# Moving the spill, value, gate and mixed-output stores to the Activation DMA queue, with two of them issued one step late

A Trainium2 kernel in Tile, reviewed for correctness before it was run.

## The reference

~~~python
import math
import jax, jax.numpy as jnp
from jax import lax
import numpy as np
D_MODEL = 1024
BATCH = 1
SEQ = 1024
DEPTH = 1
CHUNK = 64
Q_BLOCK = 128
D_MIX = D_MODEL
DIFF_HEADS = 4
DIFF_QK_DIM = 64
DIFF_V_DIM = 2 * DIFF_QK_DIM
DIFF_WIDTH = DIFF_HEADS * DIFF_V_DIM
MLA_HEADS = 4
MLA_Q_RANK = 256
MLA_KV_RANK = 128
MLA_NOPE_DIM = 128
MLA_ROPE_DIM = 64
MLA_QK_DIM = MLA_NOPE_DIM + MLA_ROPE_DIM
MLA_V_DIM = 128
MLA_WIDTH = MLA_HEADS * MLA_V_DIM
ROPE_THETA = 10000.0
REL_BUCKETS = 32
REL_MAX_DIST = 128
RMS_EPS = 1e-6
NEG_INF = -1e30
COL_DIFF_Q = DIFF_HEADS * 2 * DIFF_QK_DIM
COL_DIFF_K = DIFF_HEADS * 2 * DIFF_QK_DIM
COL_DIFF_V = DIFF_WIDTH
COL_MLA_CQ = MLA_Q_RANK
COL_MLA_CKV = MLA_KV_RANK
COL_MLA_KR = MLA_ROPE_DIM
COL_GATE = D_MIX
IN_COLS = COL_DIFF_Q + COL_DIFF_K + COL_DIFF_V + COL_MLA_CQ + COL_MLA_CKV + COL_MLA_KR + COL_GATE
kernel_name = "hybrid_diffattn_mla_parallel_heads"
def _rms_norm(x, g):
    xf = x.astype(jnp.float32)
    y = xf * lax.rsqrt(jnp.mean(xf * xf, axis=-1, keepdims=True) + RMS_EPS)
    return (y * g.astype(jnp.float32)).astype(x.dtype)
def _rope(x, cos, sin):
    x1, x2 = jnp.split(x, 2, axis=-1)
    return jnp.concatenate([x1 * cos - x2 * sin, x2 * cos + x1 * sin], axis=-1).astype(x.dtype)
def _t5_bucket(rel):
    nb = REL_BUCKETS // 2
    max_exact = nb // 2
    ret = jnp.where(rel > 0, nb, 0)
    n = jnp.abs(rel)
    nf = jnp.maximum(n, 1).astype(jnp.float32)
    large = max_exact + (jnp.log(nf / max_exact) / math.log(REL_MAX_DIST / max_exact)
                         * (nb - max_exact)).astype(jnp.int32)
    large = jnp.minimum(large, nb - 1)
    return ret + jnp.where(n < max_exact, n, large)
def setup_inputs(seed: int = 0) -> dict:
    key = jax.random.key(seed)
    ks = jax.random.split(key, 24)
    f32 = jnp.float32
    nrm = lambda k, shape, s: jax.random.normal(k, shape, f32) * s
    gain = lambda k, shape: 1.0 + 0.1 * jax.random.normal(k, shape, f32)
    x = jax.random.normal(ks[0], (BATCH, SEQ, D_MODEL), f32)
    c = jax.random.normal(ks[1], (BATCH, D_MODEL), f32)
    offset = jax.random.randint(ks[2], (BATCH, 1), 0, 1024, dtype=jnp.int32) * CHUNK
    positions = (offset + jnp.arange(SEQ, dtype=jnp.int32)[None, :]).astype(jnp.int32)
    return {
        "x": x,
        "c": c,
        "positions": positions,
        "rel_bias": nrm(ks[3], (REL_BUCKETS, DIFF_HEADS), 0.5),
        "ada_w": nrm(ks[4], (DEPTH, D_MODEL, 3 * D_MODEL), 0.5 * D_MODEL ** -0.5),
        "ada_b": nrm(ks[5], (DEPTH, 3 * D_MODEL), 0.02),
        "norm_g": gain(ks[6], (DEPTH, D_MODEL)),
        "w_in": nrm(ks[7], (DEPTH, D_MODEL, IN_COLS), D_MODEL ** -0.5),
        "diff_q_norm": gain(ks[8], (DEPTH, DIFF_QK_DIM)),
        "diff_k_norm": gain(ks[9], (DEPTH, DIFF_QK_DIM)),
        "diff_lambda": nrm(ks[10], (DEPTH, 4, DIFF_QK_DIM), 0.1),
        "diff_sub_norm": gain(ks[11], (DEPTH, DIFF_V_DIM)),
        "mla_q_a_norm": gain(ks[12], (DEPTH, MLA_Q_RANK)),
        "mla_kv_a_norm": gain(ks[13], (DEPTH, MLA_KV_RANK)),
        "w_uq": nrm(ks[14], (DEPTH, MLA_Q_RANK, MLA_HEADS * MLA_QK_DIM), MLA_Q_RANK ** -0.5),
        "w_uk": nrm(ks[15], (DEPTH, MLA_KV_RANK, MLA_HEADS * MLA_NOPE_DIM), MLA_KV_RANK ** -0.5),
        "w_uv": nrm(ks[16], (DEPTH, MLA_KV_RANK, MLA_HEADS * MLA_V_DIM), MLA_KV_RANK ** -0.5),
        "mla_q_norm": gain(ks[17], (DEPTH, MLA_QK_DIM)),
        "mla_k_norm": gain(ks[18], (DEPTH, MLA_QK_DIM)),
        "w_out": nrm(ks[19], (DEPTH, D_MIX, D_MODEL), D_MIX ** -0.5),
    }
def _layer(x, c, positions, rel_bias, layer_idx, ada_w, ada_b, norm_g, w_in,
           diff_q_norm, diff_k_norm, diff_lambda, diff_sub_norm,
           mla_q_a_norm, mla_kv_a_norm, w_uq, w_uk, w_uv, mla_q_norm, mla_k_norm, w_out):
    B, S, _ = x.shape
    mod = jax.nn.silu(c) @ ada_w + ada_b
    shift, scale, gate = jnp.split(mod, 3, axis=-1)
    h = _rms_norm(x, norm_g) * (1.0 + scale[:, None, :]) + shift[:, None, :]
    proj = h @ w_in
    cuts = np.cumsum([COL_DIFF_Q, COL_DIFF_K, COL_DIFF_V, COL_MLA_CQ, COL_MLA_CKV, COL_MLA_KR])
    dq, dk, dv, cq, ckv, kr, g = jnp.split(proj, [int(v) for v in cuts], axis=-1)
    dq = _rms_norm(dq.reshape(B, S, DIFF_HEADS, 2, DIFF_QK_DIM), diff_q_norm)
    dk = _rms_norm(dk.reshape(B, S, DIFF_HEADS, 2, DIFF_QK_DIM), diff_k_norm)
    dv = dv.reshape(B, S, DIFF_HEADS, DIFF_V_DIM)
    lam_init = 0.8 - 0.6 * math.exp(-0.3 * (layer_idx - 1))
    lam_f = diff_lambda.astype(jnp.float32)
    lam = (jnp.exp(jnp.sum(lam_f[0] * lam_f[1])) - jnp.exp(jnp.sum(lam_f[2] * lam_f[3]))
           + lam_init)
    half = MLA_ROPE_DIM // 2
    inv_freq = ROPE_THETA ** (-jnp.arange(half, dtype=jnp.float32) / half)
    ang = positions.astype(jnp.float32)[:, :, None] * inv_freq
    cos, sin = jnp.cos(ang), jnp.sin(ang)
    q_m = (_rms_norm(cq, mla_q_a_norm) @ w_uq).reshape(B, S, MLA_HEADS, MLA_QK_DIM)
    q_nope, q_pe = q_m[..., :MLA_NOPE_DIM], q_m[..., MLA_NOPE_DIM:]
    q_pe = _rope(q_pe, cos[:, :, None, :], sin[:, :, None, :])
    ckv_n = _rms_norm(ckv, mla_kv_a_norm)
    k_nope = (ckv_n @ w_uk).reshape(B, S, MLA_HEADS, MLA_NOPE_DIM)
    v_m = (ckv_n @ w_uv).reshape(B, S, MLA_HEADS, MLA_V_DIM)
    k_pe = jnp.broadcast_to(_rope(kr, cos, sin)[:, :, None, :], (B, S, MLA_HEADS, MLA_ROPE_DIM))
    q_m = _rms_norm(jnp.concatenate([q_nope, q_pe], axis=-1), mla_q_norm)
    k_m = _rms_norm(jnp.concatenate([k_nope, k_pe], axis=-1), mla_k_norm)
    key_chunk = positions // CHUNK
    diff_scale = DIFF_QK_DIM ** -0.5
    mla_scale = MLA_QK_DIM ** -0.5
    def attend_block(i):
        q0 = i * Q_BLOCK
        qpos = lax.dynamic_slice_in_dim(positions, q0, Q_BLOCK, axis=1)
        allowed = key_chunk[:, None, :] <= (qpos // CHUNK)[:, :, None]
        bucket = _t5_bucket(positions[:, None, :] - qpos[:, :, None])
        bias = jnp.transpose(rel_bias[bucket], (0, 3, 1, 2)).astype(jnp.float32)
        dq_b = lax.dynamic_slice_in_dim(dq, q0, Q_BLOCK, axis=1)
        logit_d = jnp.einsum('bqhcd,bkhcd->bchqk', dq_b, dk).astype(jnp.float32) * diff_scale
        logit_d = jnp.where(allowed[:, None, None], logit_d + bias[:, None], NEG_INF)
        p_d = jax.nn.softmax(logit_d, axis=-1)
        attn_d = p_d[:, 0] - lam * p_d[:, 1]
        o_d = jnp.einsum('bhqk,bkhd->bqhd', attn_d.astype(dv.dtype), dv)
        o_d = _rms_norm(o_d, diff_sub_norm) * (1.0 - lam_init)
        q_b = lax.dynamic_slice_in_dim(q_m, q0, Q_BLOCK, axis=1)
        logit_m = jnp.einsum('bqhd,bkhd->bhqk', q_b, k_m).astype(jnp.float32) * mla_scale
        logit_m = jnp.where(allowed[:, None], logit_m, NEG_INF)
        p_m = jax.nn.softmax(logit_m, axis=-1)
        o_m = jnp.einsum('bhqk,bkhd->bqhd', p_m.astype(v_m.dtype), v_m)
        return jnp.concatenate([o_d.reshape(B, Q_BLOCK, DIFF_WIDTH),
                                o_m.reshape(B, Q_BLOCK, MLA_WIDTH)], axis=-1)
    n_blocks = S // Q_BLOCK
    mixed = lax.map(attend_block, jnp.arange(n_blocks, dtype=jnp.int32))
    mixed = jnp.transpose(mixed, (1, 0, 2, 3)).reshape(B, S, D_MIX)
    out = (mixed * jax.nn.silu(g)) @ w_out
    return x + gate[:, None, :] * out
def reference(x, c, positions, rel_bias, ada_w, ada_b, norm_g, w_in, diff_q_norm, diff_k_norm,
              diff_lambda, diff_sub_norm, mla_q_a_norm, mla_kv_a_norm, w_uq, w_uk, w_uv,
              mla_q_norm, mla_k_norm, w_out):
    for l in range(DEPTH):
        x = _layer(x, c, positions, rel_bias, l + 1, ada_w[l], ada_b[l], norm_g[l], w_in[l],
                   diff_q_norm[l], diff_k_norm[l], diff_lambda[l], diff_sub_norm[l],
                   mla_q_a_norm[l], mla_kv_a_norm[l], w_uq[l], w_uk[l], w_uv[l],
                   mla_q_norm[l], mla_k_norm[l], w_out[l])
    return x
_drawn_inputs = setup_inputs
def setup_inputs(seed=0):
    import zlib
    import numpy as np
    out = dict(_drawn_inputs(seed))
    spreads = {}
    factors = {'rel_bias': 3.541,
     'ada_b': 5.018,
     'norm_g': 4.028,
     'diff_q_norm': 8.0,
     'diff_k_norm': 8.0,
     'diff_lambda': 8.0,
     'diff_sub_norm': 4.566,
     'mla_q_a_norm': 8.0,
     'mla_kv_a_norm': 8.0,
     'w_uq': 4.119,
     'w_uk': 4.461,
     'mla_q_norm': 8.0,
     'mla_k_norm': 8.0}
    for name, (base, spread) in spreads.items():
        noise = np.random.default_rng([zlib.crc32(name.encode()), seed]).standard_normal(out[name].shape)
        drawn = base * np.exp(spread * noise) if base else spread * noise
        out[name] = __import__('jax').numpy.asarray(drawn.astype(out[name].dtype))
    for name, factor in factors.items():
        out[name] = (out[name] * factor).astype(out[name].dtype)
    return out
~~~

## The kernel before

This version passed the check below.

Parts that the change does not touch are left out, as marked.

~~~python
import math
from contextlib import ExitStack
import concourse.bass as bass
import concourse.tile as tile
from concourse import mybir
from concourse.masks import make_identity
F32 = mybir.dt.float32
F32R = mybir.dt.float32r
I32 = mybir.dt.int32
AF = mybir.ActivationFunctionType
ALU = mybir.AluOpType
AX = mybir.AxisListType
PSUM = bass.MemoryType.PSUM
DRAM = bass.MemoryType.DRAM
P = 128
S = 1024
D = 1024
NT = S // P
KT = D // P
EPS = 1e-6
BIG = 2.0 ** 100
MAGIC = 12582912.0
THRESH = (1, 2, 3, 4, 5, 6, 7, 8, 12, 16, 23, 32, 46, 64, 91)
LAM_INIT = 0.8 - 0.6 * math.exp(-0.3 * 0)
CQ, CKV = 256, 128
COL_DQ, COL_DK, COL_DV, COL_MLA, COL_G = 0, 512, 1024, 1536, 1984
INV_2PI_LIMBS = 6
W1 = 7
MID = 4
BANKS = {"a": 2, "b": 3, "c": 2, "t": 1}
GMIN = -88.0
FIRST = "acactc"
FILL = (1, 1, 1, 1, 1, 1, 1, 1, 1, 1, 0, 0)
STAGES = {"st": 2, "mst": 3}
EVAC = 300
WRAW = 5
W_LONG, W_ALL = 3, 8
PARTIAL = 2
ORDER = (12, 13, 14, 16, 15, 17, 18, 19)
M0_LOAD = 10
BIAS_AT = 4
BIAS_BUFS = 2
GAINS = 4
class Fused:
# ... lines 45 to 50 left out
    def pool(self, ctx, name, bufs=1, **kw):
        return ctx.enter_context(self.tc.tile_pool(name=self.pre + name, bufs=bufs, **kw))
# ... lines 53 to 57 left out
    def rstd(self, out, ss, scale, pool, tag="rs"):
        a, v = self.nc.scalar.activation, self.nc.vector
        n = out.shape[1]
        x = pool.tile([P, 8], F32, name="rsx", tag=f"{tag}vx", bufs=6)[:, :n]
        t = pool.tile([P, 8], F32, name="rst", tag=f"{tag}vt", bufs=6)[:, :n]
        a(t, ss, AF.Ln, bias=self.eps_t, scale=scale)
        a(t, t, AF.Exp, scale=-0.5)
        v.tensor_scalar(x, ss, -0.5 * scale, -0.5 * EPS, op0=ALU.mult, op1=ALU.add)
        if n == 1:
            v.scalar_tensor_tensor(x, t, x, t, op0=ALU.mult, op1=ALU.mult)
# ... lines 68 to 73 left out
    def constants(self):
        nc, i = self.nc, self.i
        c = self.c = self.pool(self.ctx, "const")
        self.eps_t = c.tile([P, 1], F32, name="eps_t")
        nc.vector.memset(self.eps_t, EPS)
        self.ident_r, self.ones_r = (c.tile([P, P], F32R, name=n) for n in ("ident_r", "ones_r"))
# ... lines 80 to 91 left out
    def scratch(self, tag):
        return self.tmp.tile([P, 512], F32, name="scr", tag=tag, bufs=STAGES[tag])
    def load_gains(self, t):
# ... lines 95 to 98 left out
        self.load_rows(d, t[0:6, 768:896], srcs)
        for j, src in enumerate((i["diff_q_norm"], i["diff_k_norm"], i["mla_q_norm"][:, P:], i["mla_k_norm"][:, P:])):
            d(t[:, 64 * j : 64 * j + 64], src.to_broadcast([P, 64]))
        d(t[:, 256:512], i["diff_lambda"].rearrange("o f n -> o (f n)").to_broadcast([P, 256]))
    def gain_products(self):
        nc, c, t = self.nc, self.c, self.gains
        v = nc.vector
        self.gd = c.tile([P, 64], F32, name="gd")
        self.gm = c.tile([P, 64], F32, name="gm")
        cols = c.tile([P, 6], F32, name="cols2")
        self.mqa, self.mkva, self.gsub, self.gmc = cols[:, 0:2], cols[:, 2:3], cols[:, 3:4], cols[:, 4:5]
        self.nlam = c.tile([P, 1], F32, name="nlam")
# ... lines 111 to 126 left out
    def rope_tables(self):
        nc, i, c = self.nc, self.i, self.c
        v = nc.vector
        self.cc = self.tmp.tile([P, NT, 64], F32, name="cc")
        self.sc = self.tmp.tile([P, NT, 64], F32, name="sc")
        parts = [t[:, h * 256 : h * 256 + 256] for t in [self.scratch(tag) for tag in ("mst", "mst", "mst", "st")] for h in range(2)]
        raw = parts.pop()
        posi, posf, inv = raw[:, 0:NT].bitcast(I32), raw[:, NT : 2 * NT], raw[:, 2 * NT : 2 * NT + 32]
        nc.gpsimd.dma_start(posi, i["positions"].rearrange("o (t p) -> p (o t)", p=P))
        nc.gpsimd.dma_start(inv, i["cst"][:, 640:672])
        v.tensor_copy(posf, posi)
        buf = lambda: parts.pop().rearrange("p (t n) -> p t n", t=NT)
        ang = buf()
        v.tensor_tensor(
# ... lines 141 to 145 left out
        def reduce_turns(t):
            v.tensor_scalar(n, t, MAGIC, None, op0=ALU.add)
            v.tensor_scalar(n, n, -MAGIC, None, op0=ALU.add)
            v.tensor_tensor(t, t, n, op=ALU.subtract)
        if not self.general:
            v.tensor_scalar(n, ang, 1.0 / (2.0 * math.pi), MAGIC, op0=ALU.mult, op1=ALU.add)
            v.tensor_scalar(n, n, -MAGIC, None, op0=ALU.add)
# ... lines 153 to 201 left out
    def prologue(self):
# ... lines 203 to 208 left out
        self.sg_d = spill.tile([8, P, S], F32, name="sg_d")
        self.gate_d = spill.tile([1, D], F32, name="gate_d")
        self.vec_d = spill.tile([2, 4, 512], F32, name="vec_d")
        self.bias_d = spill.tile([2, 4, P, 256], F32, name="bias_d")
        self.md_d = spill.tile([2, 4, P, S], F32, name="md_d")
        self.dk_d, self.dq_d = (spill.tile([8, P, S], F32, name=f"d{n}_d") for n in "kq")
        self.mkp_d, self.mqp_d = (spill.tile([4, P, S], F32, name=f"mp{n}_d") for n in "kq")
        self.mk_d, self.mq_d = (spill.tile([4, P, S], F32, name=f"m{n}_d") for n in "kq")
        self.dv_d, self.mv_d = (spill.tile([4, P, NT, P], F32, name=f"{n}v_d") for n in "dm")
        hp = self.pool(self.hctx, "h")
        xp = self.pool(xctx, "x", side="right")
        ident = xp.tile([P, P], F32, name="ident")
# ... lines 221 to 223 left out
        self.hTh = hp.tile([P, KT, S], F32R, name="hTh")
        xT = [[hp.tile([P, 512], F32, name="xTk", tag="hl", bufs=2 * KT) for _ in range(KT)] for _ in range(2)]
# ... lines 226 to 236 left out
        def load_x(s):
            xt = xp.tile([P, D], F32, name="xt", tag="xt", bufs=NT)
            nc.sync.dma_start(xt, x[:, s, :])
            xs.append(xt)
        def load_ada(k):
            t = xp.tile([P, KT, 2, P], F32, name="ada", tag="ada", bufs=4)
# ... lines 243 to 249 left out
        cols = c.tile([P, 24], F32, name="cols")
        rows = [xp.tile([n, P], F32, name=f"rows{n}") for n in (KT, 3 * KT)]
# ... lines 252 to 254 left out
        sc = self.silu_c = c.tile([P, KT], F32, name="silu_c")
        scz = xp.tile([P, KT, 32], F32, name="scz")
        v.memset(scz, 0.0)
        def silu_columns():
            c_col = c.tile([P, KT], F32, name="c_col")
            self.columns(c_col, rows[0])
            a.activation(sc, c_col, AF.Exp, scale=-1.0)
            v.tensor_scalar(sc, sc, 1.0, None, op0=ALU.add)
            v.reciprocal(sc, sc)
            v.tensor_tensor(sc, sc, c_col, op=ALU.mult)
            v.tensor_copy(scz[:, :, 0], sc)
        ss = c.tile([P, NT], F32, name="ssx")
        rs = c.tile([P, NT], F32, name="rsx")
        self.ab = c.tile([P, KT, 2], F32, name="ab_mod")
        gs = {}
        def gemv(k):
            t = pt.tile([P, 512], F32, name="gv", tag="t", bufs=1)
# ... lines 272 to 274 left out
            gs[k] = xp.tile([P, 2, P], F32, name="gemv", tag="gemv", bufs=2)
            a.copy(gs[k].rearrange("p h n -> p (h n)"), t[:, 0:256])
        def modulation(k):
            g = gs.pop(k)
            m = pt.tile([P, 512], F32, name="mod", tag="t", bufs=1)
            for h in range(2):
# ... lines 281 to 285 left out
        def squares(s):
            if s % 2:
                v.tensor_tensor_reduce(
                    out=junk[1], in0=xs[s], in1=xs[s], scale=1.0, scalar=0.0, op0=ALU.mult, op1=ALU.add, accum_out=ss[:, s : s + 1]
                )
            else:
# ... lines 292 to 301 left out
        def bank_for(tag):
            return pt.tile([P, 512], F32, name="xT", tag=tag, bufs=BANKS[tag])
# ... lines 304 to 310 left out
        def modulated(b, k, src=None):
            h32 = xp.tile([P, 512], F32, name="h32", tag="h32", bufs=3)
            sl = slice(512 * b, 512 * b + 512)
            scale, shift = self.ab[:, k, 0:1], self.ab[:, k, 1:2]
            v.scalar_tensor_tensor(h32, xT[b][k] if src is None else src, scale, rbc[b], op0=ALU.mult, op1=ALU.mult)
            a.activation(self.hTh[:, k, sl], h32, AF.Identity, bias=shift)
            self.hTl[b].append(hp.tile([P, 512], F32R, name="hTl", tag="hl", bufs=2 * KT))
            v.scalar_tensor_tensor(self.hTl[b][k], h32, shift, self.hTh[:, k, sl].bitcast(F32), op0=ALU.add, op1=ALU.subtract)
        acc = {}
        def step(k, tiles, between={}):
            n = unit[2]
            hi, lo = unit[0][k], unit[1][k]
            for m, s in enumerate(tiles):
                if m in between:
                    between[m]()
                if k == 0:
                    tag = "aaccbbb"[s]
                    acc[s] = pt.tile([P, 512], F32, name="u1", tag=tag, bufs=BANKS[tag])
                x = self.hTh[:, k, s * P : s * P + P]
                nc.tensor.matmul(acc[s][:, :n], x, hi, start=k == 0, stop=False)
                nc.tensor.matmul(acc[s][:, :n], x, lo, start=False, stop=False)
            for m, s in enumerate(tiles):
                if m + len(tiles) in between:
                    between[m + len(tiles)]()
# ... lines 335 to 347 left out
        E = mybir.EngineType
        junk = [xp.tile([P, D], F32, name="junk", tag=f"junk{x}") for x in range(2)]
        rows_r = xp.tile([P, 4, P], F32, name="rows_r")
        rbc = [xp.tile([P, 512], F32, name=f"rbc{b}") for b in range(2)]
        split = lambda k: self.split_rows(unit, raws.pop(k), True)
        with self.tc.manual_schedule(engines={E.PE, E.DVE, E.Activation, E.Pool}):
            banks = [bank_for(t) for t in "aaccbb"]
# ... lines 355 to 444 left out
    def bank(self, tag, name):
        return self.pt.tile([P, 512], F32, name=name, tag=tag, bufs=BANKS[tag])
    def fetch_rows(self, col, k, n):
        w = self.i["w_in"][0].rearrange("(k p) n -> p k n", p=P)
        raw = self.wp.tile([P, 512], F32, name="wraw", tag="wraw", bufs=WRAW)[:, :n]
        self.nc.sync.dma_start(raw, w[:, k, col : col + n])
        return raw
    def weight_pair(self):
        pool, bufs = (self.wp, W_LONG) if self.wn % W_ALL < W_LONG else (self.w2, W_ALL - W_LONG)
        self.wn += 1
        return [pool.tile([P, 512], F32R, name=f"w{x}", tag=f"w{x}", bufs=bufs) for x in "hl"]
# ... lines 456 to 472 left out
    def evac_qk(self, ps, s, dst, gain):
        nc, v, tmp = self.nc, self.nc.vector, self.tmp
        sq = tmp.tile([P, 512], F32, name="sq", tag="sq", bufs=2)
        nc.scalar.activation(sq, ps, AF.Square)
        ss = tmp.tile([P, 8], F32, name="ss", tag="ss", bufs=6)
        v.tensor_reduce(ss, sq.rearrange("p (g n) -> p g n", g=8), axis=AX.X, op=ALU.add)
        r = tmp.tile([P, 8], F32, name="r", tag="r", bufs=6)
        self.rstd(r, ss, 1.0 / 64, tmp)
        x = tmp.tile([P, 8, 64], F32, name="xn", tag="xn", bufs=2)
# ... lines 482 to 484 left out
        xx = tmp.tile([P, 8, 2, 64], F32R, name="xx", tag="xx", bufs=2)
        nc.scalar.copy(xx[:, :, 0], x)
        v.tensor_tensor(xx[:, :, 1], x, xx[:, :, 0].bitcast(F32), op=ALU.subtract)
        def transpose():
            for b in range(2):
                t = self.pt.tile([P, 4, P], F32R, name="kt", tag="t", bufs=1)
                for j in range(4):
                    nc.tensor.transpose(t[:, j, :], xx[:, 4 * b + j].rearrange("p x n -> p (x n)"), self.ident_r)
                self.spill(dst, 4 * b, s, t, a=b == 0)
        return transpose
    def spill(self, dst, h0, s, t, a=True, scale=None, tag="st"):
        nc = self.nc
        st = self.tmp.tile([P, 4, P], F32, name="st", tag=tag, bufs=STAGES[tag])
        src = t.bitcast(F32)
        if scale is not None:
            nc.scalar.activation(st, src, AF.Identity, scale=scale)
        elif a:
            nc.scalar.copy(st, src)
        else:
            nc.vector.tensor_copy(st, src)
        nc.sync.dma_start(dst[h0 : h0 + 4].rearrange("h p t -> p h t")[:, :, s * P : s * P + P], st)
    def evac_v(self, t, s, dst, a):
        st = self.tmp.tile([P, 512], F32, name="vst", tag="vst", bufs=2)
        if a:
            self.nc.scalar.copy(st, t)
        else:
            self.nc.vector.tensor_copy(st, t)
        self.nc.sync.dma_start(dst.rearrange("h p s n -> p h s n")[:, :, s, :], st.rearrange("p (h n) -> p h n", h=4))
    def mla_evac(self, t, s):
        lat = self.lat[s] = self.tmp.tile([P, 448], F32, name="lat", tag="lat", bufs=NT)
        if s % 2 == 0:
            self.nc.scalar.copy(lat, t[:, 0:448])
        else:
            self.nc.vector.tensor_copy(lat, t[:, 0:448])
    def mla_latent(self, s):
        v, a, tmp, lat = self.nc.vector, self.nc.scalar, self.tmp, self.lat[s]
        sq = tmp.tile([P, 512], F32, name="sq", tag="sq", bufs=2)
        ss = tmp.tile([P, 8], F32, name="ss", tag="ss", bufs=6)
        r = tmp.tile([P, 8], F32, name="r", tag="r", bufs=6)
        a.activation(sq[:, 0:CQ], lat[:, 0:CQ], AF.Square, accum_out=ss[:, 0:1])
        a.activation(sq[:, CQ:384], lat[:, CQ:384], AF.Square, accum_out=ss[:, 1:2])
# ... lines 526 to 529 left out
    def mla_weights(self):
        nc, v, a, i, tmp = self.nc, self.nc.vector, self.nc.scalar, self.i, self.tmp
        def load(src, n, g, nm):
            hi = tmp.tile([P, n], F32R, name=f"{nm}h")
            lo = tmp.tile([P, n], F32R, name=f"{nm}l")
            w = n if n <= 512 else n // 2
            for c0 in range(0, n, w):
                sl = slice(c0, c0 + w)
                raw = self.wp.tile([P, 512], F32, name="wraw", tag="wraw", bufs=WRAW)[:, :w]
                nc.sync.dma_start(raw, src[:, sl])
                a.activation(hi[:, sl], raw, AF.Identity, scale=g)
                v.scalar_tensor_tensor(lo[:, sl], raw, g, hi[:, sl].bitcast(F32), op0=ALU.mult, op1=ALU.subtract)
            return hi, lo
# ... lines 543 to 546 left out
    def rope(self, out, src, nh, s):
        g = self.nc.gpsimd
        t = self.tmp.tile([P, 4, 64], F32, name="rt", tag="rt", bufs=1)[:, :nh, :]
# ... lines 550 to 558 left out
    def mla_tile(self, s):
        nc, v, a, tmp, pt = self.nc, self.nc.vector, self.nc.scalar, self.tmp, self.pt
        lat = self.lat.pop(s)
        kpe = tmp.tile([P, 1, 64], F32, name="kpe", tag="kpe", bufs=1)
        self.rope(kpe, lat[:, 384:448].unsqueeze(1), 1, s)
        kps = tmp.tile([P, 1], F32, name="kps", tag="kps", bufs=4)
        sq = tmp.tile([P, 512], F32, name="sq", tag="msq", bufs=2)
        a.activation(sq[:, 0:64], kpe[:, 0, :], AF.Square, accum_out=kps)
        nc.gpsimd.tensor_tensor(kpe[:, 0, :], kpe[:, 0, :], self.gm, op=ALU.mult)
        t = pt.tile([P, 3, P], F32, name="ct", tag="b", bufs=3)
        for j in range(3):
            nc.tensor.transpose(t[:, j, :], lat[:, j * P : j * P + P], self.ident)
        ch = tmp.tile([P, 3, P], F32R, name="ch", tag="ch", bufs=1)
        cl = tmp.tile([P, 3, P], F32R, name="cl", tag="cl", bufs=1)
# ... lines 573 to 575 left out
        kn = pt.tile([P, 4, P], F32, name="kn", tag="b", bufs=3)
        self.mm3(kn.rearrange("p h n -> p (h n)"), ch[:, 2], cl[:, 2], *self.wk, True, True)
        ksq = tmp.tile([P, 4, P], F32, name="ksq", tag="msq", bufs=2)
        a.activation(ksq, kn, AF.Square)
        kss = tmp.tile([P, 4], F32, name="kss", tag="kss", bufs=4)
        v.tensor_reduce(kss, ksq, axis=AX.X, op=ALU.add)
        v.tensor_scalar(kss, kss, kps[:, 0:1], None, op0=ALU.add)
        kr = tmp.tile([P, 4], F32, name="krs", tag="krs", bufs=4)
        self.rstd(kr, kss, 1.0 / 192, tmp, "mrs")
        kf = tmp.tile([P, 4, P], F32, name="kf", tag="kf", bufs=1)
        v.tensor_tensor(kf, kn, kr.unsqueeze(2).to_broadcast([P, 4, P]), op=ALU.mult)
        kp = tmp.tile([P, 4, 64], F32, name="kp", tag="kp", bufs=1)
# ... lines 588 to 590 left out
        kk = tmp.tile([P, 4, 2, 64], F32R, name="kk", tag="kk", bufs=1)
        self.split(kk[:, :, 0], kk[:, :, 1], kp)
        vv = pt.tile([P, 512], F32, name="vv", tag="b", bufs=3)
        self.mm3(vv, ch[:, 2], cl[:, 2], *self.wv, True, True)
        self.evac_v(vv, s, self.mv_d, True)
        qn = tmp.tile([P, 4, P], F32, name="qn", tag="qn", bufs=1)
        qp = tmp.tile([P, 4, 64], F32, name="qp", tag="qp", bufs=1)
        for b in range(2):
            qq = pt.tile([P, 2, 192], F32, name="qu", tag="b", bufs=3)
# ... lines 600 to 603 left out
            qsq = tmp.tile([P, 2, 192], F32, name="qsq", tag="msq", bufs=2)
            a.activation(qsq, qq, AF.Square)
            qss = tmp.tile([P, 2], F32, name="qss", tag="qss", bufs=4)
            v.tensor_reduce(qss, qsq, axis=AX.X, op=ALU.add)
            qr = tmp.tile([P, 2], F32, name="qrs", tag="qrs", bufs=4)
# ... lines 609 to 613 left out
        qk = tmp.tile([P, 4, 2, 64], F32R, name="qk", tag="qk", bufs=1)
        self.split(qk[:, :, 0], qk[:, :, 1], qp)
        yield
        for dst, src, gain in ((self.mk_d, kf, self.gmc[:, 0:1]), (self.mq_d, qn, None)):
            t = pt.tile([P, 4, P], F32, name="kqt", tag="b", bufs=3)
            for h in range(4):
                nc.tensor.transpose(t[:, h, :], src[:, h, :], self.ident)
            self.spill(dst, 0, s, t, scale=gain, tag="mst")
        yield
        for dst, src in ((self.mkp_d, kk), (self.mqp_d, qk)):
            t = pt.tile([P, 4, P], F32R, name="kqp", tag="b", bufs=3)
            for h in range(4):
                nc.tensor.transpose(t[:, h, :], src[:, h].rearrange("p x n -> p (x n)"), self.ident_r)
            self.spill(dst, 0, s, t, a=False, tag="mst")
    def projections(self):
        nc, v, a = self.nc, self.nc.vector, self.nc.scalar
# ... lines 630 to 643 left out
        def token_unit(unit, evac, gate=None):
            for s in range(NT):
# ... lines 646 to 650 left out
                if len(late) > 1:
                    fn = late.pop(0)
                    if fn is not None:
                        fn()
                for step in mla.pop(0):
                    next(step, None)
                if gate is not None:
                    next(gate, None)
                count[0] += 1
# ... lines 660 to 667 left out
    def gate_weights(self, h):
# ... lines 669 to 672 left out
        for b in range(2):
            raw = self.wp.tile([P, 4, P], F32, name="wraw", tag="wraw", bufs=WRAW)
# ... lines 675 to 677 left out
            nc.scalar.copy(hi, raw)
            (nc.vector if b else nc.gpsimd).tensor_tensor(lo, raw, hi.bitcast(F32), op=ALU.subtract)
            out.append((hi, lo))
        return out
    def gate_tile(self, unit, h, q, tag):
        v, a = self.nc.vector, self.nc.scalar
        t = self.bank(tag, "u")
        ts = slice(q * 512, q * 512 + 512)
        for k in range(KT):
            hi, lo = unit[k // 4]
            self.mm3(t, hi[:, k % 4], lo[:, k % 4], self.hTh[:, k, ts], self.hTl[q][k], k == 0, k == KT - 1)
        st = self.wp.tile([P, 512], F32, name="sgt", tag="wraw", bufs=WRAW)
        v.tensor_scalar(st, t, GMIN, None, op0=ALU.max)
        a.activation(st, st, AF.Exp, scale=-1.0)
        a.activation(st, st, AF.Ln, bias=self.ones[:, 0:1])
        a.activation(st, st, AF.Exp, scale=-1.0)
        v.tensor_tensor(st, st, t, op=ALU.mult)
        self.nc.sync.dma_start(self.sg_d[h][:, ts], st)
    def output_gate(self):
        nc, v, i = self.nc, self.nc.vector, self.i
        ada = i["ada_w"][0].rearrange("(k p) n -> p k n", p=P)
        sums = []
        for q in range(2):
            cs = slice(2 * D + q * 512, 2 * D + q * 512 + 512)
            g = self.tmp.tile([P, 512], F32, name="gsum", tag="gsum", bufs=2)
            sums.append(g)
            v.memset(g, 0.0)
            nc.gpsimd.dma_start(g[0:1, :], i["ada_b"][0:1, cs])
            for k in range(KT):
                t = self.wp.tile([P, 512], F32, name="adag", tag="wraw", bufs=WRAW)
                nc.sync.dma_start(t, ada[:, k, cs])
                v.scalar_tensor_tensor(g, t, self.silu_c[:, k : k + 1], g, op0=ALU.mult, op1=ALU.add)
                if k % 2:
                    yield
        for q, g in enumerate(sums):
            t = self.bank("t", "gps")
            nc.tensor.matmul(t, self.ones, g, start=True, stop=True)
# ... lines 715 to 717 left out
    def bias_steps(self):
# ... lines 719 to 721 left out
        tile = lambda: tmp.tile([P, 512], F32, name="bias", tag="bias", bufs=BIAS_BUFS)
        small = lambda n, dt=F32: tmp.tile([n, P], dt, name="small", tag="small", bufs=6)
# ... lines 724 to 736 left out
        for x in (rh, rl):
            nc.tensor.matmul(t, x, ohr, start=x is rh, stop=x is rl)
        vec = [tile()[0:4].bitcast(F32R) for _ in range(2)]
        v.tensor_copy(vec[0], t[0:4, :])
# ... lines 741 to 756 left out
    def load_split(self, src, hi, lo, pool=None, eng=None):
        pool, tag = (pool, "oraw") if pool else (self.m0, "raw")
        raw = pool.tile([P, 512], F32, name="raw", tag=tag, bufs=2)
        self.nc.sync.dma_start(raw, src)
        self.nc.scalar.copy(hi, raw)
        (eng or self.nc.gpsimd).tensor_tensor(lo, raw, hi.bitcast(F32), op=ALU.subtract)
    def load_v(self, pool, tag, src):
        n = src.shape[1]
        vh, vl = (pool.tile([P, n, P], F32R, name=f"v{x}", tag=tag, bufs=2) for x in "hl")
# ... lines 766 to 769 left out
    def diff_operands(self, h):
# ... lines 771 to 773 left out
        if not self.general:
            b = dp.tile([P, 2, 256], F32, name="bias", tag="bias", bufs=2)
# ... lines 776 to 779 left out
        for half in range(2):
            q = dp.tile([P, 2, 2, 512], F32, name=f"dq{half}", tag="dq", bufs=2)
# ... lines 782 to 784 left out
            if half == 0:
                for c in range(2):
                    k = dp.tile([P, S], F32, name=f"dk{c}", tag="dk", bufs=4)
# ... lines 788 to 790 left out
    def mla_operands(self, h, half):
        pool = self.mp if half else self.m0
        d = self.nc.sync.dma_start
        ts = slice(half * 512, half * 512 + 512)
        kh, kl = (pool.tile([P, 512], F32R, name=f"mk{x}", tag="mk", bufs=3) for x in "hl")
        kp = pool.tile([P, 512], F32, name="mkp", tag="mk", bufs=3)
        q = pool.tile([P, 2, 512], F32R, name="mq", tag="mq", bufs=2)
        qp = pool.tile([P, 2, 512], F32, name="mqp", tag="mq", bufs=2)
        src = self.mqp_d[h].rearrange("(x r) t -> r x t", x=2)
        for r in (0, 64):
            d(qp[r : r + 64], src[:, :, ts])
        d(kp, self.mkp_d[h][:, ts])
        self.load_split(self.mk_d[h][:, ts], kh, kl, eng=self.nc.vector)
        self.load_split(self.mq_d[h][:, ts], q[:, 0], q[:, 1], eng=self.nc.vector)
        return kh, kl, kp.bitcast(F32R), q, qp.bitcast(F32R)
    def mla_values(self, h, half):
        return self.load_v(self.mp if half else self.m0, "mv", self.mv_d[h][:, 4 * half : 4 * half + 4])
    def scores(self, passes, extra, gtile, p, mx, sm, whole):
        nc = self.nc
        klen = p.shape[1]
        if not self.general and not extra:
            nc.gpsimd.memset(p[0:64, klen - 64 :], BIG)
        if self.general:
# ... lines 814 to 819 left out
        for c0, n in chunks:
# ... lines 821 to 823 left out
            ops = passes(c0, w)
            for j, (q, k) in enumerate(ops):
                self.last_mm = nc.tensor.matmul(lg[:, :w], q, k, start=j == 0, stop=j == len(ops) - 1 and not add)
            for j, m in enumerate(add):
                w = min(n, 256)
                self.last_mm = nc.tensor.matmul(lg[:, n - w : n], self.ident_r, m[:, 256 - w : 256], start=False, stop=j == len(add) - 1)
# ... lines 830 to 832 left out
            else:
                m = n if extra or c0 + n < klen else n - 64
                nc.vector.tensor_scalar(
                    o[:, :m], lg[:, :m], 1.0, mx if c0 else None, op0=ALU.mult, op1=ALU.min, accum_out=mx
# ... lines 837 to 842 left out
        if self.general:
            nc.vector.tensor_reduce(mx, p, axis=AX.X, op=ALU.min)
        nc.scalar.activation(p, p, AF.Exp, bias=mx, scale=-1.0, accum_out=sm)
    def ptile(self, c, pr, klen):
        if self.general:
            t = self.dp.tile([P, S], F32, name=f"p{c}", tag=f"p{c}", bufs=2 - c)
        elif c:
            t = self.dp.tile([P, S], F32, name="p1", tag="p1", bufs=2)
        else:
            t = self.dp.tile([P, (pr % 2 + 3) * 256], F32, name="p0", tag=f"p0_{pr % 2}", bufs=2)
        return t[:, :klen]
    def mla_ptile(self, pr, klen):
        if self.general:
            t = self.mp.tile([P, S], F32, name="p0", tag="p0", bufs=2)
        else:
            t = (self.mp if pr > 1 else self.m0).tile([P, (pr + 1) * 256], F32, name="p0", tag=f"p0_{pr}", bufs=2)
        return t[:, :klen]
    def general_tile(self, row, i, pool):
        if not self.general:
            return None
        t = pool.tile([P, S], F32, name="gt", tag="gt", bufs=1)
        self.nc.sync.dma_start(t, self.gen_d[row, i])
        return t
    def transpose_probs(self, pr, ptiles):
# ... lines 867 to 869 left out
        for b in range(nkb // 2):
            t = self.bank("a", "pt")
            if b == nkb // 2 - 1 and not self.general:
                order = [None, (2 * b + 1, 1), (2 * b, 0), (2 * b, 1)]
                h, l = self.last
# ... lines 875 to 877 left out
            else:
                order = [(2 * b, 0), (2 * b, 1), (2 * b + 1, 0), (2 * b + 1, 1)]
                h = self.ap.tile([P, 512], F32R, name="pTh", tag="pTh", bufs=3)
                l = self.ap.tile([P, 512], F32R, name="pTl", tag="pTl", bufs=3)
                lo = 0
                out[2 * b] = (h[:, 0:256], l[:, 0:256])
                out[2 * b + 1] = (h[:, 256:512], l[:, 256:512])
            for j, e in enumerate(order):
                if e is not None:
                    nc.tensor.transpose(t[:, j * P : j * P + P], ptiles[e[1]][:, e[0] * P : e[0] * P + P], self.ident)
            nc.scalar.copy(h[:, lo:512], t[:, lo:512])
# ... lines 889 to 897 left out
    def diff_probs(self, opnd, h, pr):
# ... lines 899 to 901 left out
        for j in range(2):
            i = 2 * pr + j
            klen = S if self.general else (i + 1) * P
            mx = ap.tile([P, 2], F32, name="mx", tag="mx", bufs=6)
            sm = ap.tile([P, 2], F32, name="sm", tag="sm", bufs=6)
# ... lines 907 to 920 left out
    def diff_out(self, vv, h, pr, ptiles):
        pT = self.transpose_probs(pr, ptiles)
        acc = self.av(pT, vv)
        o = self.dp.tile([P, 256], F32, name="o", tag="o", bufs=3)
        self.nc.scalar.copy(o, acc)
        hi = self.dp.tile([P, 256], F32R, name="sqd", tag="sqd", bufs=2)
        lo = self.dp.tile([P, 256], F32R, name="sql", tag="sql", bufs=1)
        self.nc.scalar.activation(hi, o, AF.Square)
        g = self.nc.gpsimd
        sq = self.dp.tile([P, 256], F32, name="sq", tag="sq", bufs=1)
        g.tensor_tensor(sq, o, o, op=ALU.mult)
        g.tensor_tensor(lo, sq, hi.bitcast(F32), op=ALU.subtract)
        return lambda: self.diff_norm(h, pr, o, hi, lo)
    def diff_norm(self, h, pr, o, hi, lo):
        nc, v, a = self.nc, self.nc.vector, self.nc.scalar
        sl = slice(pr * 256, pr * 256 + 256)
        sg = self.dp.tile([P, 256], F32, name="sgs", tag="sgs", bufs=1)
        nc.sync.dma_start(sg, self.sg_d[h][:, sl])
        ms = self.bank("c", "ms")
        for x in (hi, lo):
            nc.tensor.matmul(ms[:, 0:256], self.ones_r, x, start=x is hi, stop=x is lo)
        ms = ms[:, 0:256]
        a.activation(ms, ms, AF.Ln, bias=self.eps_t, scale=1.0 / P)
        a.activation(ms, ms, AF.Exp, scale=-0.5)
        v.scalar_tensor_tensor(o, o, self.gsub[:, 0:1], ms, op0=ALU.mult, op1=ALU.mult)
        nc.gpsimd.tensor_tensor(sg, o, sg, op=ALU.mult)
        a.copy(hi, sg)
        hi = hi.bitcast(F32)
        nc.gpsimd.tensor_tensor(o.bitcast(F32R), sg, hi, op=ALU.subtract)
        for x, t in enumerate((hi, o)):
            nc.sync.dma_start(self.md_d[x, h][:, sl], t)
    def mla_probs(self, opnd, h, pr):
        nc, v, ap = self.nc, self.nc.vector, self.ap
        ptiles = []
        for j in range(2):
            i = 2 * pr + j
            klen = S if self.general else (i + 1) * P
            mx = ap.tile([P, 2], F32, name="mx", tag="mx", bufs=6)
            sm = ap.tile([P, 2], F32, name="sm", tag="sm", bufs=6)
            sl = slice(i % 4 * P, i % 4 * P + P)
            q, qp = opnd[i // 4][3:]
            def passes(c0, w):
                kh, kl, kp = (t[:, c0 % 512 : c0 % 512 + w] for t in opnd[c0 // 512][:3])
                return [(q[:, 0, sl], kh), (q[:, 0, sl], kl), (q[:, 1, sl], kh), (qp[:, 0, sl], kp), (qp[:, 1, sl], kp)]
# ... lines 965 to 969 left out
        return ptiles
    def mla_out(self, vv, h, pr, ptiles):
        pT = self.transpose_probs(pr, ptiles)
        acc = self.av(pT, vv)
        sl = slice(pr * 256, pr * 256 + 256)
        self.nc.vector.tensor_tensor(self.sg[h][:, sl], acc, self.sg[h][:, sl], op=ALU.mult)
    def mixing(self):
        nc, v, a, i = self.nc, self.nc.vector, self.nc.scalar, self.i
        ap = self.ap = self.pool(self.rctx, "att", side="right")
        dctx = ExitStack()
        self.m0 = self.pool(self.rctx, "mla0", side="right")
        dp = self.dp = self.pool(dctx, "diff", side="right")
        units = {0: self.gate_weights(0)}
        zf = dp.tile([P, 256], F32, name="zf", tag="sqd", bufs=2)[:, 0:P]
        v.memset(zf, 0.0)
        self.last = tuple(ap.tile([P, 512], F32R, name=f"last{x}") for x in "hl")
        for t in self.last:
            v.tensor_copy(t[:, 0:P], zf)
        opnds = {("d", 0): self.diff_operands(0)}
        vals = {"d": self.load_v(dp, "dv", self.dv_d[0])}
        gates = [(h, q) for h in range(8) for q in range(2)]
        todo = [(s, q) for q in range(2) for s in (6, 7, 4, 5, 2, 3, 0, 1)]
        outs = list(todo)
        wo, mixed, res = {}, {}, {}
        x, y = (t[0].rearrange("(t p) n -> p t n", p=P) for t in (i["x"], self.out))
        self.sg = {}
        def gate(tag="t", after=None):
            h, q = gates.pop(0)
            if q == 0 and h < 7:
                units[h + 1] = self.gate_weights(h + 1)
            with ExitStack() as c:
                if after is not None:
                    c.enter_context(self.tc.issue_after(after.ins))
                self.gate_tile(units[h], h, q, tag)
        def load_sg(h):
            self.sg[h] = (rp if h else mp).tile([P, S], F32, name=f"sg{h}")
            nc.sync.dma_start(self.sg[h], self.sg_d[4 + h])
        def pair(pool, tag, n, bufs):
            return tuple(pool.tile([P, n], F32R, name=f"{tag}{x}", tag=tag, bufs=bufs) for x in "hl")
        def load_wout(j, q):
            wo[j, q] = pair(rp if q else mp, "wo", 512, 8)
            self.load_split(i["w_out"][0][j * P : j * P + P, q * 512 : q * 512 + 512], *wo[j, q], pool=mp)
        def products(acc, s, q, heads, first, last, cols=slice(0, 512)):
            sl = slice(s * P, s * P + P)
            for j in heads:
                (oh, ol), (wh, wl) = mixed[j], wo[j, q]
                self.mm3(acc[:, cols], oh[:, sl], ol[:, sl], wh[:, cols], wl[:, cols], j == first, j == last)
        def partial():
            if todo:
                s, q = todo.pop(0)
                acc = self.bank("t", "o")
                products(acc, s, q, range(4), 0, 3)
                sl = slice(q * 512, q * 512 + 512)
                res[s, q] = rp.tile([P, 512], F32, name=f"res{s}{q}")
                v.tensor_tensor(res[s, q], acc, og[:, sl], op=ALU.mult)
        def add_input(s, q):
            t = self.m0.tile([P, 512], F32, name="x", tag="raw", bufs=2)
            nc.sync.dma_start(t, x[:, s, q * 512 : q * 512 + 512])
            nc.gpsimd.tensor_tensor(res[s, q], res[s, q], t, op=ALU.add)
        def finish(acc, s, q, cols=slice(0, 512)):
            sl = slice(q * 512 + cols.start, q * 512 + cols.stop)
            t = rp.tile([P, 512], F32, name="yt", tag="yt", bufs=2)[:, cols]
# ... lines 1032 to 1040 left out
        steps[-4:] = steps[:-5:-1]
        if not self.general:
            steps[12:20] = [steps[n] for n in ORDER]
        last_d = max(n for n, s in enumerate(steps) if s[0] == "d")
        first_m = min(n for n, s in enumerate(steps) if s[0] == "m")
        pending, norm = [], None
        for n in range(len(steps) + 2):
# ... lines 1048 to 1058 left out
            if n < len(steps):
                k, h, pr = steps[n]
                if (k, h) not in opnds:
                    opnds[k, h] = self.diff_operands(h) if k == "d" else [self.mla_operands(h, x) for x in range(2)]
                pending.append((k, h, pr, (self.diff_probs if k == "d" else self.mla_probs)(opnds[k, h], h, pr)))
            if n == 0:
                for tag in FIRST:
                    gate(tag)
                if self.flag is not None:
                    position_flag(nc, i, self.flag, dp.tile([P, 512], F32, name="pos", tag="p1", bufs=2), self.bank("c", "pf"), self.ones)
            if n == 15:
                og = mp.tile([P, D], F32, name="gate")
                nc.sync.dma_start(og, self.gate_d.to_broadcast([P, D]))
                for j in range(4):
                    load_wout(j, 0)
            if norm is not None:
                norm()
                norm = None
                if n > last_d and all(p[0] == "m" for p in pending) and "r" not in vals:
                    vals["r"] = True
                    dctx.close()
                    rp = self.pool(self.rctx, "res", side="right")
                    raw = [[rp.tile([P, S], F32, name="mixd", tag="mix", bufs=8) for _ in range(2)] for _ in range(4)]
                    for ts in (slice(768, 1024), slice(256, 768), slice(0, 256),):
                        for j in range(4):
                            for m in range(2):
                                nc.sync.dma_start(raw[j][m][:, ts], self.md_d[m, j][:, ts])
                    for j in range(4):
                        mixed[j] = [t.bitcast(F32R) for t in raw[j]]
                    for j in range(4):
                        load_wout(j, 1)
            lag = 0 if self.general or n >= len(steps) else 1 if n < first_m else 2
            while len(pending) > lag:
                k, h, pr, p = pending.pop(0)
                if k == "d":
                    norm = self.diff_out(vals[k], h, pr, p)
# ... lines 1095 to 1107 left out
            elif "r" in vals and todo:
                for _ in range(PARTIAL):
                    partial()
                if len(todo) in (0, 8):
                    for j in range(4):
                        load_wout(4 + j, 0 if todo else 1)
                if not todo:
                    for j in range(4):
                        mixed[4 + j] = pair(rp, "mix", S, 8)
# ... lines 1117 to 1123 left out
        groups = [(g, q) for q in range(2) for g in ((6, 7, 4, 5), (2, 3, 0, 1))]
        for n, (g, q) in enumerate(groups):
            accs = [self.bank(tags[(4 * n + m) % 8], "o") for m in range(4)]
            if n == 0:
# ... lines 1128 to 1140 left out
    def general_tiles(self):
# ... lines 1142 to 1144 left out
        self.gen_d = dp.tile([5, NT, P, S], F32, name="gen_d")
        with ExitStack() as ctx:
            tp = self.pool(ctx, "gen")
            pos = i["positions"]
            ki = tp.tile([P, S], I32, name="ki")
            nc.sync.dma_start(ki, pos.to_broadcast([P, S]))
            qi = tp.tile([P, NT], I32, name="qi")
            nc.sync.dma_start(qi, pos.rearrange("o (t p) -> p (o t)", p=P))
            rb = tp.tile([P, P], F32, name="rb")
            nc.sync.dma_start(rb, i["rel_bias"].rearrange("b h -> (b h)").unsqueeze(0).to_broadcast([P, P]))
            def limbs(src, shape, nm):
                out = []
                for j, (sh, msk) in enumerate(((12, None), (None, 4095), (6, 63))):
                    t = tp.tile(shape, I32, name=f"{nm}t", tag=f"{nm}t")
                    if sh is not None:
                        v.tensor_scalar(t, src, sh, None, op0=ALU.arith_shift_right)
                        if msk is not None:
                            v.tensor_scalar(t, t, msk, None, op0=ALU.bitwise_and)
                    else:
                        v.tensor_scalar(t, src, msk, None, op0=ALU.bitwise_and)
                    f = tp.tile(shape, F32, name=f"{nm}{j}")
# ... lines 1166 to 1170 left out
            for t in range(NT):
                dh = tp.tile([P, S], F32, name="dh", tag="dh", bufs=2)
                rel = tp.tile([P, S], F32, name="rel", tag="rel", bufs=2)
                v.tensor_scalar(dh, kh, qh[:, t : t + 1], None, op0=ALU.subtract)
                v.tensor_scalar(rel, kc, qc[:, t : t + 1], None, op0=ALU.subtract)
                mask = tp.tile([P, S], F32, name="mask", tag="mask", bufs=2)
# ... lines 1177 to 1181 left out
                n = tp.tile([P, S], F32, name="n", tag="n", bufs=2)
                v.scalar_tensor_tensor(n, rel, -1.0, rel, op0=ALU.mult, op1=ALU.max)
                bk = tp.tile([P, S], F32, name="bk", tag="bk", bufs=2)
# ... lines 1185 to 1187 left out
                for h in range(4):
                    b = tp.tile([P, S], F32, name="b", tag="b", bufs=2)
                    for k in range(32):
                        if k == 16:
                            continue
                        one = tp.tile([P, S], F32, name="one", tag="one", bufs=2)
# ... lines 1194 to 1242 left out
def hybrid_layer(tc, ins, out, mode="both"):
    with ExitStack() as ctx:
        nc = tc.nc
        flag = ctx.enter_context(tc.tile_pool(name="flag", bufs=1)).tile([1, 1], I32, name="flag") if mode == "both" else None
# ... lines 1247 to 1257 left out
_INS = [
# ... lines 1259 to 1273 left out
def kernel(**inputs):
# ... lines 1275 to 1279 left out
    for name in _INS:
        a = _np.ascontiguousarray(inputs[name])
        arrays[f"in_{name}_dram"] = a
        args[name] = nc.dram_tensor(f"in_{name}_dram", a.shape, mybir.dt.from_np(a.dtype), kind="ExternalInput").ap()
    a = _constants()
    arrays["in_cst_dram"] = a
    args["cst"] = nc.dram_tensor("in_cst_dram", a.shape, F32, kind="ExternalInput").ap()
    out = nc.dram_tensor("out_0_dram", (1, S, D), F32, kind="ExternalOutput").ap()
# ... lines 1288 to 1292 left out
~~~

## The change

Stores whose last producer is the Scalar engine are issued from that engine's own DMA queue, so the Sync queue stays free for loads. The gate store, whose producer is the Vector engine, and the low half of the attention output, whose producer is GpSimd, are parked in `self.stores`. They are issued from the Scalar queue when the next tile of the same kind comes by, so that the in-order Scalar stream does not stall on another engine. The last parked store of each kind is flushed before its data is loaded back or its pool closes.

~~~diff
--- before.py
+++ after.py
@@ -501,16 +501,16 @@
         elif a:
             nc.scalar.copy(st, src)
         else:
             nc.vector.tensor_copy(st, src)
-        nc.sync.dma_start(dst[h0 : h0 + 4].rearrange("h p t -> p h t")[:, :, s * P : s * P + P], st)
+        (nc.scalar if a or scale is not None else nc.sync).dma_start(dst[h0 : h0 + 4].rearrange("h p t -> p h t")[:, :, s * P : s * P + P], st)
     def evac_v(self, t, s, dst, a):
         st = self.tmp.tile([P, 512], F32, name="vst", tag="vst", bufs=2)
         if a:
             self.nc.scalar.copy(st, t)
         else:
             self.nc.vector.tensor_copy(st, t)
-        self.nc.sync.dma_start(dst.rearrange("h p s n -> p h s n")[:, :, s, :], st.rearrange("p (h n) -> p h n", h=4))
+        (self.nc.scalar if a else self.nc.sync).dma_start(dst.rearrange("h p s n -> p h s n")[:, :, s, :], st.rearrange("p (h n) -> p h n", h=4))
     def mla_evac(self, t, s):
         lat = self.lat[s] = self.tmp.tile([P, 448], F32, name="lat", tag="lat", bufs=NT)
         if s % 2 == 0:
             self.nc.scalar.copy(lat, t[:, 0:448])
@@ -687,13 +687,14 @@
             hi, lo = unit[k // 4]
             self.mm3(t, hi[:, k % 4], lo[:, k % 4], self.hTh[:, k, ts], self.hTl[q][k], k == 0, k == KT - 1)
         st = self.wp.tile([P, 512], F32, name="sgt", tag="wraw", bufs=WRAW)
         v.tensor_scalar(st, t, GMIN, None, op0=ALU.max)
+        self.store("g")
         a.activation(st, st, AF.Exp, scale=-1.0)
         a.activation(st, st, AF.Ln, bias=self.ones[:, 0:1])
         a.activation(st, st, AF.Exp, scale=-1.0)
         v.tensor_tensor(st, st, t, op=ALU.mult)
-        self.nc.sync.dma_start(self.sg_d[h][:, ts], st)
+        self.stores["g"] = self.sg_d[h][:, ts], st
     def output_gate(self):
         nc, v, i = self.nc, self.nc.vector, self.i
         ada = i["ada_w"][0].rearrange("(k p) n -> p k n", p=P)
         sums = []
@@ -930,11 +931,15 @@
         sq = self.dp.tile([P, 256], F32, name="sq", tag="sq", bufs=1)
         g.tensor_tensor(sq, o, o, op=ALU.mult)
         g.tensor_tensor(lo, sq, hi.bitcast(F32), op=ALU.subtract)
         return lambda: self.diff_norm(h, pr, o, hi, lo)
+    def store(self, what):
+        if what in self.stores:
+            self.nc.scalar.dma_start(*self.stores.pop(what))
     def diff_norm(self, h, pr, o, hi, lo):
         nc, v, a = self.nc, self.nc.vector, self.nc.scalar
         sl = slice(pr * 256, pr * 256 + 256)
+        self.store("o")
         sg = self.dp.tile([P, 256], F32, name="sgs", tag="sgs", bufs=1)
         nc.sync.dma_start(sg, self.sg_d[h][:, sl])
         ms = self.bank("c", "ms")
         for x in (hi, lo):
@@ -946,10 +951,10 @@
         nc.gpsimd.tensor_tensor(sg, o, sg, op=ALU.mult)
         a.copy(hi, sg)
         hi = hi.bitcast(F32)
         nc.gpsimd.tensor_tensor(o.bitcast(F32R), sg, hi, op=ALU.subtract)
-        for x, t in enumerate((hi, o)):
-            nc.sync.dma_start(self.md_d[x, h][:, sl], t)
+        nc.scalar.dma_start(self.md_d[0, h][:, sl], hi)
+        self.stores["o"] = self.md_d[1, h][:, sl], o
     def mla_probs(self, opnd, h, pr):
         nc, v, ap = self.nc, self.nc.vector, self.ap
         ptiles = []
         for j in range(2):
@@ -979,8 +984,9 @@
         dctx = ExitStack()
         self.m0 = self.pool(self.rctx, "mla0", side="right")
         dp = self.dp = self.pool(dctx, "diff", side="right")
         units = {0: self.gate_weights(0)}
+        self.stores = {}
         zf = dp.tile([P, 256], F32, name="zf", tag="sqd", bufs=2)[:, 0:P]
         v.memset(zf, 0.0)
         self.last = tuple(ap.tile([P, 512], F32R, name=f"last{x}") for x in "hl")
         for t in self.last:
@@ -1000,8 +1006,10 @@
             with ExitStack() as c:
                 if after is not None:
                     c.enter_context(self.tc.issue_after(after.ins))
                 self.gate_tile(units[h], h, q, tag)
+                if not gates:
+                    self.store("g")
         def load_sg(h):
             self.sg[h] = (rp if h else mp).tile([P, S], F32, name=f"sg{h}")
             nc.sync.dma_start(self.sg[h], self.sg_d[4 + h])
         def pair(pool, tag, n, bufs):
@@ -1075,8 +1083,9 @@
                 norm()
                 norm = None
                 if n > last_d and all(p[0] == "m" for p in pending) and "r" not in vals:
                     vals["r"] = True
+                    self.store("o")
                     dctx.close()
                     rp = self.pool(self.rctx, "res", side="right")
                     raw = [[rp.tile([P, S], F32, name="mixd", tag="mix", bufs=8) for _ in range(2)] for _ in range(4)]
                     for ts in (slice(768, 1024), slice(256, 768), slice(0, 256),):
~~~

## The check

The check is the build for the chip, then a run in the instruction-level simulator with its race detector on. The run must end, and the outputs must be finite and agree with the reference within bounds. The ways it can end:

A. it passes
B. a data race: two accesses to the same memory (SBUF, PSUM or DRAM) that nothing orders, a PSUM bank conflict among them
C. a semaphore race: a wait that different increments can meet, or an increment or clear that is not ordered with a wait and can change what the wait sees
D. deadlock or hang: instructions wait on each other for ever, whether the build finds the cycle, the simulator stops, or the run times out
E. NaN or inf turns up in an output or on the way
F. wrong values: finite, but they differ from the reference by more than the check allows
G. a read of memory that was never written or still holds another tile's data, or an access out of bounds
H. the build refuses the kernel: no space, an operand or instruction that the hardware rules do not allow, or a check of the builder such as low-precision accumulation
I. the chip stops the program with an error

## The review, before the run

**Late gate store against its readers.** `diff_norm` reads `self.sg_d[h][:, sl]` and `load_sg` reads `self.sg_d[4 + h]`. A read traced before the parked store would see unwritten DRAM.
- `FIRST` runs six gates at n = 0: heads 0 to 2, both halves. Each `gate_tile` flushes its predecessor, so only (2,1) is parked afterwards.
- The ten ones in `FILL` bring the other ten gates. The first of them, (3,0), flushes (2,1).
- On the fast path the first norm is traced at n = 2, and head 2's second half is read near n = 12.
- Head 3 is gated and flushed by about n = 2 or 3, and read from about n = 14.
- The general path has lag 0 and norms at n = 1, still after `FIRST`.
- The last gate (7,1) is flushed inside `gate()` by `if not gates: self.store("g")`, because `gates` was popped at entry. Code after that call, including a pool close, comes later in the trace.
- The `load_sg` call site is not shown. `sg_d[4]` is complete once (5,0) is traced, about n = 4.

**Slots of `wraw` (5).** A parked `st` lives until the next `gate_tile`. Between its first write and its store come at most two raw tiles from `gate_weights` and the next `st`. That makes four live tiles, so no slot cycle forms even if slots rotate strictly.

**Late `o` store.** `o` has 3 slots. o_k is stored at the start of norm k+1, and only o_{k+1} is allocated in between. With `ORDER`, the last difference step is position 16.
- It is popped at n = 18 and normed at n = 19, when `pending` holds only "m" entries.
- That norm flushes its predecessor. Then `self.store("o")` flushes the last one before `dctx.close()` and before the `md_d` loads.
- In general mode the same happens at n = 16.
- `hi` (`sqd`, 2 slots) is stored at once, before the next `diff_out`.

**Scalar stream cycles.** For its data, every new Scalar DMA waits only on work earlier in the trace.
- Spill and value stores wait on the Scalar copy just before them.
- The parked gate store waits on the previous tile's `v.tensor_tensor`.
- The parked `o` store waits on the previous norm's GpSimd subtract.
- None of these needs a later Scalar instruction, so program order on that engine cannot close a loop.

**Ordering between queues.** The Trainium skill's DMA page says queue placement never orders a read after a write; only completion semaphores do. The DRAM buffers are tiles of the `spill` pool, so Tile inserts these waits for either queue. The Scalar copy followed by a Scalar DMA is likewise a tracked dependency. `st`, `vst`, `o` and `hi` cannot be rewritten before their DMA ends, because a slot's release depends on every accessor.

**Legality.** The same DMA page counts both SP and ACT as hardware descriptor queues that may not cast. All sources and destinations are F32, and `hi` is bitcast before its store. Access patterns are unchanged.

**State.** `self.stores = {}` is set in `mixing` before any gate or norm, once per instance. The keys "g" and "o" are each popped before being set again.

**PSUM and numerics.** No matmul, bank or arithmetic changes.

Least trusted place: the parked gate tile in `wraw` around the closing of its pool, since that close is not shown. The flush inside `gate()` covers it.

Chances: A 92%, B 1.5%, C 1%, D 2.5%, E 0.5%, F 0.5%, G 1%, H 0.7%, I 0.3%.

Forecast: A

## The result

The version passed the check. It also gave the right result on a Trainium2 chip.

## Which parts matter

Each of these was run through the same check:

- the change without its part at lines 505 to 505 (from `nc.sync.dma_start(dst[h0 : h0 + 4].rearrange("h p t -> p h t")[:, :, s`) of the kernel before: passed the check
- the change without its part at lines 512 to 691 (from `self.nc.sync.dma_start(dst.rearrange("h p s n -> p h s n")[:, :, s, :]`) of the kernel before: produced NaN or inf ("NonfiniteError: sg_d_68 has 32768 nan elements, 100%")

## Why

The change does two things. It moves stores from the Sync queue to the Scalar queue, and it parks two kinds of store in `self.stores` so that they are issued one tile late. The first part carries little risk; the second needs a flush for every park.

**Queue choice.** The run with the spill line put back on `nc.sync` also passed, so the check passes with that store on either queue. The DRAM buffers `dk_d`, `mk_d`, `dv_d`, `sg_d` and `md_d` are tiles of the `spill` pool. Tile tracks their accesses and inserts the waits whichever engine issues the DMA.

**Parked gate store.** `gate_tile` ends with `self.stores["g"] = self.sg_d[h][:, ts], st`, a dictionary slot that holds one entry. The next `gate_tile` calls `self.store("g")` before it sets the key again, so each entry is issued once. `gates` holds 8 × 2 = 16 entries, so fifteen are flushed by their successors. The last goes out through `if not gates: self.store("g")`, which works because `gates.pop(0)` runs at entry.

The run without lines 512 to 691 shows the slip. It takes out the early `self.store("g")` (and the `evac_v` queue change) but leaves the park. Each tile then overwrites the previous entry, and only the last of sixteen reaches DRAM. The tool reported "NonfiniteError: sg_d_68 has 32768 nan elements, 100%". 32768 is 128 × 256, the shape of the load `nc.sync.dma_start(sg, self.sg_d[h][:, sl])` in `diff_norm`. The lost store shows up as NaN because the simulator fills unwritten memory with NaN; that filling belongs to the simulator.

**Park before read.** Tracing order decides what a load sees. `FIRST` has six tags, so after its gates at n = 0 heads 0 to 2 are gated and only (2,1) is parked. With a lag of 1 the first norm is traced at n = 2, on head 0, whose two stores are already issued. Had the norm of some half been traced before its flush, the load would have had no writer to wait for (not run).

**Parked `o` store.** `diff_norm` k parks o_k. The next `diff_out` takes another `o`, and norm k+1 calls `self.store("o")` first. Two tiles still await their stores at that point, against `bufs=3`. The last entry has no successor, so `self.store("o")` stands before `dctx.close()` and before the loads from `self.md_d`. Without that line the low half of one 256-column piece would never be written. Moved below the loads, the loads would come first in code order. Neither was run.

**`wraw` slots.** At the flush in `gate_tile` the live tiles can be the parked `st`, two raw tiles of `gate_weights` and the new `st`: four, against `WRAW = 5`.

**Scalar stream.** The flush of the gate store waits for the previous tile's `v.tensor_tensor`. The new tile's `v.tensor_scalar(st, t, GMIN, ...)` follows it in code on the Vector engine, and the `Exp` just after the flush needs that result anyway. No new Scalar DMA needs a later Scalar instruction.

**Not settled.** The last-tile flushes of "g" and "o" were not removed in any run. The `evac_v` change was never removed alone. The placement of the ten later gates and the calls of `load_sg` are in lines left out. Nothing shows whether the `general` path was executed. No timing is shown.

## On a chip

The version also gave the right result on a Trainium2 chip, so the simulator pass is confirmed for that run. The Trainium skill's page on DMA bandwidth and descriptors says that sharing a queue or an engine does not order a read after a write, and only the full completion count does. How much slack those waits had on the chip is shown by nothing here.

## The review in hindsight

The forecast was right. The deciding step was the accounting of parks against flushes: "Each `gate_tile` flushes its predecessor", together with "The keys "g" and "o" are each popped before being set again." The run without the early flush breaks exactly that property and ends in NaN in `sg_d`.

The review also counted the `ORDER` permutation through to the last difference step and found the final `self.store("o")` ahead of both the pool close and the `md_d` loads. No run tests that line by removing it, but the count agrees with the printed loop if the step list, which is left out, puts its sixteen difference steps first.

One point of emphasis: it named the closing of the `wraw` pool as the least trusted place. The more fragile thing, visible in the diff, was the one-entry dictionary. A second park without a pop drops a store silently, with no error at build time. The review checked this under "State" and in its count of the gates, and it said that a read traced before a parked store would see unwritten DRAM. It did not name an overwritten entry as a way to fail.

## What to carry to other kernels

When a store is deferred into a one-entry holder, count parks against flushes over all trips, the last one included, and check that every flush stands in code before the next park and before the first load of that data. In the run shown, the dropped stores were reported as NaN in the DRAM tile they should have filled, which rests on the simulator's filling of unwritten memory. Moving one tracked F32 store between two hardware queues passed with the move and without it; that does not clear other queue moves, so check the legality of the transfer and the in-order stream of the new engine as well as which stores are issued and when, and the slots the deferred tiles hold.
